# A change to a kernel

A Trainium2 kernel in Tile. Each change is traced through the code before it is run; then its result is given, and at the end why.

## The inputs

From the reference program:

~~~python
D_MODEL = 1024
BATCH = 1
SEQ = 256
DEPTH = 2
GRID_W = 64
CTX_LEN = 256
EPS = 1e-6
ROPE_BASE = 10000.0
SSM_HEADS = 16
SSM_HEAD_DIM = 64
SSM_INNER = SSM_HEADS * SSM_HEAD_DIM
SSM_GROUPS = 2
SSM_STATE = 128
SSM_CONV = 5
SSM_CHUNK = 128
SSM_CONV_DIM = SSM_INNER + 2 * SSM_GROUPS * SSM_STATE
SWA_Q_HEADS = 8
SWA_KV_HEADS = 2
SWA_HEAD_DIM = 128
SWA_WINDOW = 128
SWA_BLOCK = 128
MLA_HEADS = 8
MLA_Q_RANK = 384
MLA_KV_RANK = 256
MLA_NOPE = 128
MLA_ROPE = 64
MLA_QK = MLA_NOPE + MLA_ROPE
MLA_V = 128
MLA_Q_BLOCK = 128
N_BRANCH = 3
FFN_HIDDEN = -(-8 * D_MODEL // (3 * 256)) * 256
IN_WIDTHS = (
    SSM_CONV_DIM,
    2 * SSM_HEADS,
    SWA_KV_HEADS * SWA_HEAD_DIM,
    SWA_KV_HEADS * SWA_HEAD_DIM,
    MLA_KV_RANK,
    MLA_ROPE,
    SSM_INNER,
    SWA_Q_HEADS * SWA_HEAD_DIM,
    MLA_Q_RANK,
    N_BRANCH * D_MODEL,
)
N_KV_SPLITS = 6
KV_COLS = sum(IN_WIDTHS[:N_KV_SPLITS])
IN_COLS = sum(IN_WIDTHS)
kernel_name = 'hybrid_ssd_swa_mla_dit_block'
~~~

The reference program's inputs, by name, type and shape:

~~~text
x: float32 [1, 256, 1024]
c: float32 [1, 1024]
ctx: float32 [1, 256, 1024]
c_ctx: float32 [1024]
w_mod: float32 [2, 1024, 6144]
b_mod: float32 [2, 6144]
norm1_g: float32 [2, 1024]
norm2_g: float32 [2, 1024]
w_in: float32 [2, 1024, 7904]
ssm_conv_w: float32 [2, 5, 1536]
ssm_conv_b: float32 [2, 1536]
ssm_dt_bias: float32 [2, 2, 16]
ssm_a_log: float32 [2, 2, 16]
ssm_d: float32 [2, 16]
ssm_norm_g: float32 [2, 1024]
swa_q_norm_g: float32 [2, 128]
swa_k_norm_g: float32 [2, 128]
swa_sink: float32 [2, 8]
mla_q_lat_g: float32 [2, 384]
mla_kv_lat_g: float32 [2, 256]
w_mla_uq: float32 [2, 384, 1536]
w_mla_ukv: float32 [2, 256, 2048]
mla_q_norm_g: float32 [2, 192]
mla_k_norm_g: float32 [2, 192]
w_p_ssm: float32 [2, 1024, 1024]
w_p_swa: float32 [2, 1024, 1024]
w_p_mla: float32 [2, 1024, 1024]
w_out: float32 [2, 1024, 1024]
w_ffn_in: float32 [2, 1024, 5632]
w_ffn_out: float32 [2, 2816, 1024]
~~~

## The kernel

This version passes the check below. Parts that the changes do not touch are left out, as marked.

~~~python
# ... lines 1 to 5 stand in the diff
from concourse import mybir
F32 = mybir.dt.float32
F32R = mybir.dt.float32r
BF16 = mybir.dt.bfloat16
AF = mybir.ActivationFunctionType
ALU = mybir.AluOpType
AX = mybir.AxisListType
PSUM = bass.MemoryType.PSUM
DRAM = bass.MemoryType.DRAM
P = 128
D = 1024
KT = 8
SEQ = 256
CTX = 256
DEPTH = 2
# ... lines 21 to 25 left out
NEG = -1.0e30
# ... lines 27 to 33 stand in the diff
        self.n = 0
        self.c = es.enter_context(tc.tile_pool(name="const", bufs=1))
        self.lp = es.enter_context(tc.tile_pool(name="layer", bufs=1))
        self.sm = es.enter_context(tc.tile_pool(name="small", bufs=3))
# ... lines 38 to 43 stand in the diff
        return f"{s}_{self.n}"
    def U(self, dt=F32, name="u"):
        return self.u.tile([P, 512], dt, tag="u", name=self.nm(name))
    def S(self, shape, tag, dt=F32, bufs=None):
        return self.sm.tile(list(shape), dt, tag=tag, name=self.nm(tag), bufs=bufs)
    def PS(self, tag):
        return self.pp.tile([P, 512], F32, tag=tag, name=self.nm(tag), bufs={"mm": 4, "s": 2, "t": 2}[tag])
    def wraw(self, src, n):
        raw = self.w.tile([P, WB], F32, tag="raw", name=self.nm("raw"), bufs=3)
        self.nc.sync.dma_start(raw[:, :n], src)
        return raw
    def wsplit(self, src, n):
        nc = self.nc
        raw = self.wraw(src, n)
        hi = self.w.tile([P, WB], F32R, tag="hi", name=self.nm("hi"))
# ... lines 59 to 63 left out
        mm = self.nc.tensor.matmul
        mm(out, a[0], b[0], start=start, stop=False)
        mm(out, a[0], b[1], start=False, stop=False)
        mm(out, a[1], b[0], start=False, stop=stop)
    def hilo(self, hi, lo, src, scale=None):
        nc = self.nc
        if scale is None:
            nc.scalar.activation(hi, src, AF.Copy)
            nc.vector.tensor_tensor(lo, src, hi.bitcast(F32), ALU.subtract)
        else:
            nc.scalar.activation(hi, src, AF.Identity, scale=scale)
            nc.vector.scalar_tensor_tensor(lo, src, scale, hi.bitcast(F32), ALU.mult, ALU.subtract)
    def rsqrt(self, out, v):
        self.nc.gpsimd.tensor_tensor(out, v, self.mhalf[:, 0 : v.free_size()], ALU.pow)
    def setup(self):
# ... lines 79 to 89 left out
        self.g2 = load("g2", [P, DEPTH, KT])
# ... lines 91 to 99 left out
        th = self.S([P, KT, 2], "cth")
        self.cs = c.tile([P, KT, 2], F32, name="cs")
# ... lines 102 to 120 stand in the diff
            nc.vector.tensor_scalar(gm, o, 1.0, None, ALU.add)
# ... lines 122 to 128 stand in the diff
        hs = []
        for k in range(KT):
# ... lines 131 to 144 stand in the diff
            v = self.S([P, 2], "nv")
            nc.vector.tensor_scalar(v, st[:, 0:2], 1.0 / D, EPS, ALU.mult, ALU.add)
            rs = self.S([P, 2], "nrs")
            self.rsqrt(rs, v)
            dg = self.U(name="ndg")[:, 0:256]
            for j in range(2):
                nc.vector.tensor_scalar(dg[:, j * P : (j + 1) * P], self.ident, rs[:, j : j + 1], None, ALU.mult)
            bc = self.PS("t")
            nc.tensor.matmul(bc[:, 0:256], self.ones, dg, start=True, stop=True)
            for k in range(KT):
                t = self.U(name="nt")[:, 0:256]
                nc.vector.scalar_tensor_tensor(t, x(k, s), gm[:, k, s : s + 1], bc[:, 0:256], ALU.mult, ALU.mult)
                hi, lo = hs[k][0][:, c], hs[k][1][:, c]
# ... lines 158 to 163 stand in the diff
        hi, lo = self.wsplit(src, 1024)
        for k in range(KT):
            w = slice(k * P, (k + 1) * P)
            self.mm3(ps[:, :n], (hi[:, w], lo[:, w]), (act[k][0][:, cols], act[k][1][:, cols]), k == 0, k == KT - 1)
        return ps[:, :n]
    def lin_b(self, blocks, act, n, tts):
        pss = {tt: self.PS("mm") for tt in tts}
        k0, tot = 0, sum(b[1] for b in blocks)
        for src, nk in blocks:
            hi, lo = self.wsplit(src, nk * n)
            for tt in tts:
                for k in range(nk):
                    a = act[k0 + k]
                    c = slice(tt * P, (tt + 1) * P)
                    w = slice(k * n, (k + 1) * n)
# ... lines 179 to 184 stand in the diff
        def load(name, shape):
            t = lp.tile(list(shape), F32, tag="p_" + name, name=self.nm("p_" + name))
# ... lines 187 to 189 left out
        for name, shape in (("convw", [P, 12, 5]), ("convb", [P, 12]), ("rowp", [P, 32 + 32 + 16 + 8]),
                            ("ssm_ng", [P, KT]), ("gswa", [P, 2]), ("gmla", [P, 2]), ("glat", [P, 5])):
# ... lines 192 to 209 left out
        for i in range(2):
# ... lines 211 to 214 left out
            for key, src, w, g in (("rs", ropes, P, gr[:, i * P : (i + 1) * P]), ("rm", ropem, 64, g)):
# ... lines 216 to 222 left out
                p[key].append(t)
    def rope(self, out, x, tab, tt, nh, w, tmp):
# ... lines 225 to 230 left out
        for b in range(2):
            for a in range(2):
                o = slice(a * 2 * f + b * f, a * 2 * f + b * f + f)
                i = slice(a * 2 * f + (1 - b) * f, a * 2 * f + (1 - b) * f + f)
# ... lines 235 to 243 stand in the diff
            ps = self.PS("s")
            score(ps, nk)
            rmax = self.S([P, 1], "rmax", bufs=4)
            nc.vector.tensor_reduce(rmax, ps[:, :nk], AX.X, ALU.max)
            nm = self.S([P, 1], "nm", bufs=4)
            if sink is None:
                nc.vector.tensor_scalar(nm, rmax, -scale, None, ALU.mult)
            else:
                nc.vector.tensor_scalar(nm, rmax, -scale, sink[1], ALU.mult, ALU.min)
            pt = self.U(name="prob")
            den = self.S([P, 1], "den", bufs=4)
            nc.scalar.activation(pt[:, :nk], ps[:, :nk], AF.Exp, bias=nm, scale=scale, accum_out=den)
            if sink is not None:
                es = self.S([P, 1], "esink", bufs=4)
                nc.scalar.activation(es, nm, AF.Exp, bias=sink[0])
# ... lines 259 to 264 stand in the diff
            s = col // 2
            if s not in groups:
                groups[s] = (kts, [(self.U(F32R, "pth"), self.U(F32R, "ptl")) for _ in range(len(kts) // 2)])
# ... lines 268 to 273 stand in the diff
                self.mm3(O[:, s * 256 : s * 256 + 256], vt(k), (pts[i // 2][0][:, c], pts[i // 2][1][:, c]),
                         i == 0, i == len(kts) - 1)
        n = 256 * len(groups)
        self.hilo(yhi[:, :n], ylo[:, :n], O[:, :n])
    def ssm_inproj(self, l, h):
        nc, d, p = self.nc, self.d, self.p
        tts = range(4)
        lat = self.lat = self.lp.tile([P, 4, 320], F32, tag="lat", name=self.nm("lat"))
# ... lines 282 to 288 stand in the diff
            nc.scalar.activation(lat[:, tt, :], ps[:, 0:320], AF.Copy)
            nc.scalar.activation(sq[:, 0:256], ps[:, 0:256], AF.Square, accum_out=ssl[:, tt : tt + 1])
            nc.scalar.activation(sq[:, 256:320], ps[:, 256:320], AF.Square, accum_out=ssl[:, 4 + tt : 5 + tt])
        nc.vector.tensor_scalar(ssl[:, 0:4], ssl[:, 0:4], 1.0 / 256, EPS, ALU.mult, ALU.add)
        nc.vector.tensor_scalar(ssl[:, 4:8], ssl[:, 4:8], 1.0 / 64, EPS, ALU.mult, ALU.add)
        rsl = self.S([P, 8], "rsl", bufs=1)
        self.rsqrt(rsl, ssl)
        for tt in tts:
            nc.vector.tensor_scalar(lat[:, tt, 0:256], lat[:, tt, 0:256], rsl[:, tt : tt + 1], None, ALU.mult)
            nc.vector.tensor_scalar(lat[:, tt, 256:320], lat[:, tt, 256:320], rsl[:, 4 + tt : 5 + tt], None, ALU.mult)
# ... lines 299 to 302 left out
        nc.scalar.activation(e, e, AF.Exp, scale=-1.0)
# ... lines 304 to 316 left out
        ps = self.PS("t")
# ... lines 318 to 335 left out
        ps = self.PS("t")
# ... lines 337 to 340 left out
    def conv_tile(self, l, h, m, cols):
        nc, p = self.nc, self.p
        n = cols.stop - cols.start
        ns = n // 256
        ps = self.lin_a(self.d["w_xbc"][l, m], h, cols)
        pad = self.S([P, 2, 260], "cpad", bufs=2)
        nc.gpsimd.memset(pad[:, 0:ns, 0:2], 0.0)
        nc.gpsimd.memset(pad[:, 0:ns, 258:260], 0.0)
        nc.scalar.activation(pad[:, 0:ns, 2:258], ps.rearrange("p (s t) -> p s t", s=ns), AF.Copy)
        v = self.U(name="cv")
        v3 = v[:, :n].rearrange("p (s t) -> p s t", s=ns)
        w = p["convw"]
        nc.vector.tensor_scalar(v3, pad[:, 0:ns, 0:256], w[:, m, 0:1], p["convb"][:, m : m + 1], ALU.mult, ALU.add)
        for j in range(1, 5):
            nc.vector.scalar_tensor_tensor(v3, pad[:, 0:ns, j : j + 256], w[:, m, j : j + 1], v3, ALU.mult, ALU.add)
        th = self.U(name="cth")
# ... lines 357 to 368 stand in the diff
                for g in range(2):
                    o = (j * 2 + g) * P
                    nc.tensor.transpose(ps[:, o : o + P], self.bT[g][:, (2 * i + j) * P : (2 * i + j + 1) * P], self.ident)
# ... lines 372 to 380 stand in the diff
                    nc.tensor.transpose(ps[:, i * P : (i + 1) * P], vs[i][:, tt * P : (tt + 1) * P], self.ident)
                t = self.U(name="xs")
                nc.scalar.activation(t, ps, AF.Copy)
                self.xs[tt, g] = t
    def zproj(self, l, h, tts):
# ... lines 386 to 398 stand in the diff
            return ap.unsqueeze(2).to_broadcast([P, 8, 64])
        v8 = lambda t: t.rearrange("p (h w) -> p h w", h=8)
        bt = lambda tt: self.btok[tt // 2][:, (tt % 2) * 256 + g * P : (tt % 2) * 256 + g * P + P]
        def state(tt, dr, prev):
            xd = self.U(name="xd")
            nc.gpsimd.tensor_tensor(v8(xd), v8(self.xs[tt, g]), b64(self.wd[:, tt, dr, hs]), ALU.mult)
            ps = self.PS("s")
            nc.tensor.matmul(ps, bt(tt), xd, start=True, stop=True)
            hn = self.U(name="hst")
            if prev is None:
                nc.scalar.activation(hn, ps, AF.Copy)
# ... lines 410 to 416 left out
        hin[0, 0] = state(3, 0, hin[0, 3])
# ... lines 418 to 423 stand in the diff
            nc.tensor.matmul(ps[:, 0:P], self.bT[g][:, tc_], self.cTt[g][:, tc_], start=True, stop=True)
            cb = self.S([P, 2, P], "cb", bufs=2)
# ... lines 426 to 428 left out
            xs = self.xs[tt, g]
            nc.gpsimd.tensor_tensor(v8(xf), v8(xs), b64(self.dt[:, tt, 0, hs]), ALU.mult)
            nc.gpsimd.tensor_tensor(v8(xb), v8(xs), b64(self.dt[:, tt, 1, hs]), ALU.mult)
            yd = self.PS("s")
            for q in range(2):
                e = [self.U(name="ef"), self.U(name="eb")]
                for dr in range(2):
                    r0 = tt * 32 + dr * 16 + 8 * g + 4 * q
                    nc.scalar.dma_start(e[dr].rearrange("p (h i) -> p h i", h=4),
                                        self.scr[r0 : r0 + 4, :].partition_broadcast(P))
# ... lines 439 to 447 left out
                nc.vector.tensor_tensor(e3(e[1]), e3(e[0]), cb[:, 1].unsqueeze(1).to_broadcast([P, 4, P]), ALU.mult)
# ... lines 449 to 454 stand in the diff
            nc.vector.tensor_tensor(xs, xs, yd, ALU.add)
            for dr in range(2):
                if (dr, tt) in hin:
                    ps = self.PS("t")
                    nc.tensor.matmul(ps, self.cTt[g][:, tc_], hin[dr, tt], start=True, stop=True)
# ... lines 460 to 474 stand in the diff
        nc.vector.tensor_scalar(v[:, :n], v[:, :n], 1.0 / D, 4 * EPS, ALU.mult, ALU.add)
        rs = self.S([P, 4], "ssr", bufs=1)
        self.rsqrt(rs[:, :n], v[:, :n])
        for tt in tts:
            for g in range(2):
                nc.vector.tensor_scalar(self.z[tt, g], self.z[tt, g], rs[:, tt : tt + 1], None, ALU.mult)
        ys = []
        for m in range(KT):
            ps = self.PS("t")
            for tt in tts:
                nc.tensor.transpose(ps[:, tt * P : (tt + 1) * P], self.z[tt, m // 4][:, (m % 4) * P : (m % 4 + 1) * P], self.ident)
            yh, yl = self.U(F32R, "yh"), self.U(F32R, "yl")
            self.hilo(yh[:, : n * P], yl[:, : n * P], ps[:, : n * P], scale=p["ssm_ng"][:, m : m + 1])
            ys.append((yh, yl))
# ... lines 489 to 495 stand in the diff
        ss = self.S([P, 4, 2], "ssk", bufs=1)
        for tt in range(4):
            o = slice((tt % 2) * 256, (tt % 2) * 256 + 256)
            nc.scalar.activation(kr[tt // 2][:, o], pss[tt][:, 0:256], AF.Copy)
            sq = self.U(name="sq")
            for j in range(2):
                nc.scalar.activation(sq[:, 0:P], pss[tt][:, j * P : (j + 1) * P], AF.Square, accum_out=ss[:, tt, j : j + 1])
            self.hilo(vh[tt // 2][:, o], vl[tt // 2][:, o], pss[tt][:, 256:512])
        v = ss.rearrange("p a b -> p (a b)")
        nc.vector.tensor_scalar(v, v, 1.0 / P, EPS, ALU.mult, ALU.add)
        rs = self.S([P, 4, 2], "rsk", bufs=1)
        self.rsqrt(rs.rearrange("p a b -> p (a b)"), v)
        for i in range(2):
            x = kr[i].rearrange("p (a w) -> p a w", a=4)
            nc.vector.tensor_tensor(x, x, rs[:, 2 * i : 2 * i + 2].rearrange("p a b -> p (a b)").unsqueeze(2).to_broadcast([P, 4, P]), ALU.mult)
        ro = self.U(name="ro")
        tmp = self.U(name="rt")
        for tt in range(2):
            o = slice(tt * 256, tt * 256 + 256)
            w3 = lambda t: t[:, o].rearrange("p (h w) -> p h w", h=2)
            self.rope(w3(ro), w3(kr[0]), p["rs"][1], tt, 2, P, w3(tmp))
        self.kT = []
        for g in range(2):
            ps = self.PS("t")
            for tt in range(4):
                src = (ro if tt < 2 else kr[1])[:, (tt % 2) * 256 + g * P : (tt % 2) * 256 + g * P + P]
                nc.tensor.transpose(ps[:, tt * P : (tt + 1) * P], src, self.ident)
            kh, kl = self.U(F32R, "kTh"), self.U(F32R, "kTl")
            self.hilo(kh[:, 0:256], kl[:, 0:256], ps[:, 0:256])
# ... lines 525 to 534 stand in the diff
            qr[tt] = self.U(name="qraw")
            nc.scalar.activation(qr[tt], pss[tt], AF.Copy)
            sq = self.U(name="sq")
            nc.scalar.activation(sq, pss[tt], AF.Square)
            nc.vector.tensor_reduce(ss[:, tt, :], sq.rearrange("p (h w) -> p h w", h=4), AX.X, ALU.add)
        nt = len(tts) * 4
        v = ss.rearrange("p a b -> p (a b)")[:, :nt]
        nc.vector.tensor_scalar(v, v, 1.0 / P, EPS, ALU.mult, ALU.add)
        rs = self.S([P, 4, 4], "rsq", bufs=1)
        self.rsqrt(rs.rearrange("p a b -> p (a b)")[:, :nt], v)
        v4 = lambda t: t.rearrange("p (h w) -> p h w", h=4)
        for tt in tts:
# ... lines 547 to 552 left out
        for i in range(4):
            ps = self.PS("t")
# ... lines 555 to 557 left out
            self.hilo(qh[:, 0:256], ql[:, 0:256], ps[:, 0:256])
            if n == 512:
                self.hilo(qh[:, 256:512], ql[:, 256:512], ps[:, 256:512], scale=p["gswa"][:, 0:1])
            qT.append((qh, ql))
        vh, vl = self.vs
        kh, kl = self.kT[g]
# ... lines 564 to 570 stand in the diff
                def f(ps, nk):
                    k0 = 0 if tt < 2 else 256
                    a = (qT[i][0][:, c], qT[i][1][:, c])
                    self.mm3(ps[:, :nk], a, (kh[:, k0 : k0 + nk], kl[:, k0 : k0 + nk]), True, tt >= 2)
                    if tt < 2:
                        o = slice((1 - tt) * P, (1 - tt) * P + P)
                        nc.tensor.matmul(ps[:, o], self.identb, self.maskb[:, tt, :], start=False, stop=True)
# ... lines 578 to 587 stand in the diff
        for j in range(2):
            ps = self.PS("t")
            for tt in range(4):
                nc.tensor.transpose(ps[:, tt * P : (tt + 1) * P], self.lat[:, tt, j * P : (j + 1) * P], self.ident)
            a, b = self.U(F32R, "ckh"), self.U(F32R, "ckl")
            self.hilo(a, b, ps, scale=p["glat"][:, 3 + j : 4 + j])
            self.ckT.append((a, b))
        kro, tmp = self.U(name="kro"), self.U(name="rt")
        for tt in range(4):
            o = slice(tt * P, tt * P + 64)
            w3 = lambda t: t.unsqueeze(1)
            self.rope(w3(kro[:, o]), w3(self.lat[:, tt, 256:320]), p["rm"][1] if tt < 2 else p["gkr"][1], tt, 1, 64, w3(tmp[:, o]))
            nc.vector.tensor_copy(kro[:, tt * P + 64 : tt * P + P], kro[:, o])
        ps = self.PS("t")
        for tt in range(4):
            nc.tensor.transpose(ps[:, tt * P : (tt + 1) * P], kro[:, tt * P : (tt + 1) * P], self.ident)
# ... lines 604 to 610 stand in the diff
            cq[tt] = self.U(name="cq")
            nc.scalar.activation(cq[tt][:, 0:384], pss[tt][:, 0:384], AF.Copy)
            sq = self.U(name="sq")
            nc.scalar.activation(sq[:, 0:384], pss[tt][:, 0:384], AF.Square, accum_out=ss[:, tt : tt + 1])
        n = len(tts)
        nc.vector.tensor_scalar(ss[:, :n], ss[:, :n], 1.0 / 384, EPS, ALU.mult, ALU.add)
        rs = self.S([P, 4], "rscq", bufs=1)
        self.rsqrt(rs[:, :n], ss[:, :n])
        for tt in tts:
            nc.vector.tensor_scalar(cq[tt][:, 0:384], cq[tt][:, 0:384], rs[:, tt : tt + 1], None, ALU.mult)
        self.cqT = []
        for j in range(3):
            ps = self.PS("t")
            for tt in tts:
                nc.tensor.transpose(ps[:, tt * P : (tt + 1) * P], cq[tt][:, j * P : (j + 1) * P], self.ident)
# ... lines 626 to 635 stand in the diff
        ss = self.S([P, 4, 2], "ssk", bufs=1)
        for tt in range(4):
            o = slice((tt % 2) * 256, (tt % 2) * 256 + 256)
            pv = pss[tt].rearrange("p (h c w) -> p h c w", h=2, c=2)
            o3 = lambda t: t[:, o].rearrange("p (h w) -> p h w", h=2)
            nc.scalar.activation(o3(kr[tt // 2]), pv[:, :, 0, :], AF.Copy)
            sq = self.U(name="sq")
            for j in range(2):
                nc.scalar.activation(sq[:, 0:P], pv[:, j, 0, :], AF.Square, accum_out=ss[:, tt, j : j + 1])
            self.hilo(o3(vh[tt // 2]), o3(vl[tt // 2]), pv[:, :, 1, :])
        v = ss.rearrange("p a b -> p (a b)")
        nc.vector.tensor_scalar(v, v, 1.0 / P, EPS, ALU.mult, ALU.add)
        rs = self.S([P, 4, 2], "rsk", bufs=1)
# ... lines 649 to 653 left out
        for j in range(2):
            ps = self.PS("t")
            for tt in range(4):
                nc.tensor.transpose(ps[:, tt * P : (tt + 1) * P],
                                    kr[tt // 2][:, (tt % 2) * 256 + j * P : (tt % 2) * 256 + j * P + P], self.ident)
# ... lines 659 to 665 stand in the diff
            qr[tt] = self.U(name="qraw")
            nc.scalar.activation(qr[tt][:, 0:384], pss[tt][:, 0:384], AF.Copy)
            sq = self.U(name="sq")
            nc.scalar.activation(sq[:, 0:384], pss[tt][:, 0:384], AF.Square)
            nc.vector.tensor_reduce(ss[:, tt, 0:2], sq[:, 0:256].rearrange("p (h w) -> p h w", h=2), AX.X, ALU.add)
            nc.vector.tensor_reduce(ss[:, tt, 2:4], sq[:, 256:384].rearrange("p (h w) -> p h w", h=2), AX.X, ALU.add)
        nt = len(tts)
        nc.vector.tensor_scalar(ss[:, :nt, 0:2], ss[:, :nt, 0:2], 1.0 / P, EPS, ALU.mult, ALU.add)
        nc.vector.tensor_scalar(ss[:, :nt, 2:4], ss[:, :nt, 2:4], 1.0 / 64, EPS, ALU.mult, ALU.add)
        rs = self.S([P, 4, 4], "rsq", bufs=1)
        self.rsqrt(rs.rearrange("p a b -> p (a b)")[:, : 4 * nt], ss.rearrange("p a b -> p (a b)")[:, : 4 * nt])
        rot = {}
        for tt in tts:
# ... lines 679 to 689 left out
        for j in range(2):
            ps = self.PS("t")
# ... lines 692 to 694 left out
            self.hilo(a[:, :n], b[:, :n], ps[:, :n], scale=p["gmla"][:, 0:1])
            qT.append((a, b))
            ps = self.PS("t")
            for tt in tts:
                nc.tensor.transpose(ps[:, tt * P : (tt + 1) * P], rot[tt][:, j].rearrange("p c w -> p (c w)"), self.ident)
            a = self.U(F32R, "qR")
# ... lines 701 to 707 stand in the diff
            def vt(k):
                o = slice((k % 2) * 256 + j * P, (k % 2) * 256 + j * P + P)
                return vh[k // 2][:, o], vl[k // 2][:, o]
            def score(tt):
                c = slice(tt * P, (tt + 1) * P)
                def f(ps, nk):
                    k0 = 0 if tt < 2 else 256
                    ks = slice(k0, k0 + nk)
                    self.mm3(ps[:, :nk], (qT[j][0][:, c], qT[j][1][:, c]), (kh[:, ks], kl[:, ks]), True, False)
                    nc.tensor.matmul(ps[:, :nk], qR[j][:, c], rh[:, ks], start=False, stop=False)
# ... lines 718 to 735 stand in the diff
        for m in range(KT):
            ps = self.lin_a(self.d["w_p"][l, b, m], ys, cols)
            t = gates[m][:, :n]
            nc.vector.scalar_tensor_tensor(t, t, 1.0, ps, ALU.add, ALU.mult)
# ... lines 740 to 750 stand in the diff
            t = self.U(name="x")
# ... lines 752 to 790 stand in the diff
            self.hilo(a[:, :n], b[:, :n], merged[m][:, :n])
# ... lines 792 to 801 stand in the diff
            t = self.U(name="fg")
            nc.scalar.activation(t[:, :n], ps, AF.Tanh, scale=0.5)
            nc.vector.scalar_tensor_tensor(t[:, :n], t[:, :n], 1.0, ps, ALU.add, ALU.mult)
            ps = self.lin_a(d["w_fi"][l, 2 * i + 1], h, cols)
            nc.vector.tensor_tensor(t[:, :n], t[:, :n], ps, ALU.mult)
# ... lines 807 to 819 stand in the diff
            for nk in (8, 8, 6):
                hi, lo = self.wsplit(d["w_fo"][l, m][:, k0 * P : (k0 + nk) * P], nk * P)
                for k in range(nk):
                    w = slice(k * P, (k + 1) * P)
# ... lines 824 to 838 stand in the diff
    with ExitStack() as es:
        Kern(tc, nc, d, es).run()
def pack(i):
    f = np.float32
    L = DEPTH
    ca = np.ascontiguousarray
    o = {}
    def part(v, *lead):
        return ca(np.moveaxis(v.reshape(*lead, -1, P), -1, -2))
    def wa(w):
        n, k, m = w.shape
        return ca(w.reshape(n, k // P, P, m // P, P).transpose(0, 3, 2, 1, 4)).reshape(n, m // P, P, -1)
    def wb(w, nk):
        n, k, m = w.shape
        return ca(w.reshape(n, k // (P * nk), nk, P, m).transpose(0, 1, 3, 2, 4)).reshape(n, k // (P * nk), P, nk * m)
# ... lines 854 to 860 stand in the diff
    w = i["w_in"]
    cuts = np.cumsum([0, 1536, 32, 256, 256, 256, 64, 1024, 1024, 384, 3072])
    xbc, dt, k, v, ckv, kr, z, q, cq, gt = [w[:, :, cuts[j] : cuts[j + 1]] for j in range(10)]
    o["w_xbc"] = wa(xbc)
    o["w_ckd"] = wb(np.concatenate([ckv, kr, dt], axis=-1), 2)
    o["w_kv"] = wb(np.concatenate([k, v], axis=-1), 2)
    o["w_q"] = np.stack([wb(q[:, :, g * 512 : g * 512 + 512], 2) for g in range(2)], axis=1)
    o["w_z"] = np.stack([wb(z[:, :, g * 512 : g * 512 + 512], 2) for g in range(2)], axis=1)
    o["w_cq"] = wb(cq, 2)
    o["w_g"] = wa(gt)
    uq = i["w_mla_uq"].reshape(L, 384, 4, 2, 192)
# ... lines 872 to 896 left out
        return np.stack([c, c], axis=2).reshape(SEQ, w), np.stack([-s, s], axis=2).reshape(SEQ, w)
# ... lines 898 to 917 left out
~~~

## The check

Each version is built for the chip and then run in the instruction-level simulator with its race detector on. The run must end, and the outputs must be finite and agree with the reference within bounds. A version can fail by a data race, a semaphore race, a deadlock, NaN or inf, wrong values, a read of memory that it has not written, or a refusal by the build. The simulator fills memory that was never written with NaN and refuses most reads of bytes that still belong to an earlier tile. Tile gives a tile its slot at its first write; tiles of one tag take their slots in the order in which the code first writes them, while other ready work may be reordered; a deadlock over slots is found when the kernel is built.

## Change 1, to the kernel above

~~~diff
--- before.py
+++ after.py
@@ -1,5 +1,6 @@
 import math
 from contextlib import ExitStack
+from itertools import chain
 import numpy as np
 import concourse.bass as bass
 import concourse.tile as tile
@@ -27,7 +28,20 @@
 SWA_SCALE = 128 ** -0.5
 MLA_SCALE = 192 ** -0.5
 WB = 1024
-NU = 74
+NU = 67
+def weave(main, fill):
+    acc = 0.0
+    while True:
+        try:
+            acc += next(main) or 0
+        except StopIteration as e:
+            return e.value
+        while acc >= 1:
+            acc -= 1
+            next(fill, None)
+def drain(gen):
+    for _ in gen:
+        pass
 class Kern:
     def __init__(self, tc, nc, d, es):
         self.tc, self.nc, self.d, self.es = tc, nc, d, es
@@ -38,6 +52,7 @@
         self.w = es.enter_context(tc.tile_pool(name="wts", bufs=2))
         self.u = es.enter_context(tc.tile_pool(name="units", bufs=NU))
         self.pp = es.enter_context(tc.tile_pool(name="psum", bufs=4, space=PSUM))
+        self.nacc = es.enter_context(tc.tile_pool(name="nacc", bufs=1))
         self.dr = es.enter_context(tc.tile_pool(name="scr", bufs=1, space=DRAM))
     def nm(self, s):
         self.n += 1
@@ -102,19 +117,42 @@
         nc.scalar.activation(th, self.cT, AF.Tanh, scale=0.5)
         nc.vector.scalar_tensor_tensor(self.cs, th, 1.0, self.cT, ALU.add, ALU.mult)
         nc.vector.tensor_scalar(self.cs, self.cs, 0.5, None, ALU.mult)
+        self.crow = c.tile([P, 2, D], F32, name="crow")
+        nc.scalar.dma_start(self.crow, d["crow"].partition_broadcast(P))
+        self.junk = c.tile([P, D], BF16, name="junk")
+        for s in range(2):
+            th = self.w.tile([P, WB], F32, tag="raw", name=self.nm("raw"), bufs=3)
+            nc.scalar.activation(th, self.crow[:, s, :], AF.Tanh, scale=0.5)
+            nc.vector.scalar_tensor_tensor(th, th, 1.0, self.crow[:, s, :], ALU.add, ALU.mult)
+            nc.vector.tensor_scalar(self.crow[:, s, :], th, 0.5, None, ALU.mult)
         self.mod = [c.tile([P, 48, 2], F32, name=f"mod{l}") for l in range(DEPTH)]
         self.gm = [[c.tile([P, KT, 2], F32, name=f"gm{l}{i}") for i in range(2)] for l in range(DEPTH)]
-    def modulation(self, l, ch):
+    def mod_pe(self, l, ch):
         nc = self.nc
         ps = self.PS("t")
         for m in range(8):
-            raw = self.wraw(self.d["w_mod"][l, ch * 8 + m], 1024)
+            raw = self.wraw(self.d["w_mod0"][m], 1024)
             for k in range(KT):
                 nc.tensor.matmul(ps[:, 2 * m : 2 * m + 2], raw[:, k * P : (k + 1) * P], self.cs[:, k, :],
                                  start=(k == 0), stop=(k == KT - 1))
         o = self.mod[l][:, ch * 8 : ch * 8 + 8, :]
+        nc.vector.tensor_copy(o, ps[:, 0:16].rearrange("p (m s) -> p m s", s=2))
+        self.mod_end(l, ch)
+    def mod_dve(self, l, ch):
+        nc = self.nc
+        for m in range(8):
+            raw = self.wraw(self.d["w_modT"][l, ch * 8 + m], 1024)
+            for s in range(2):
+                nc.vector.tensor_tensor_reduce(self.junk, raw, self.crow[:, s, :], 1.0, 0.0, ALU.mult, ALU.add,
+                                               self.mod[l][:, ch * 8 + m, s : s + 1])
+            if m == 7:
+                self.mod_end(l, ch)
+            yield
+    def mod_end(self, l, ch):
+        nc = self.nc
+        o = self.mod[l][:, ch * 8 : ch * 8 + 8, :]
         b = self.bmod[:, l, ch * 8 : ch * 8 + 8].unsqueeze(2).to_broadcast([P, 8, 2])
-        nc.vector.tensor_tensor(o, ps[:, 0:16].rearrange("p (m s) -> p m s", s=2), b, ALU.add)
+        nc.vector.tensor_tensor(o, o, b, ALU.add)
         if ch in (1, 4):
             g = (self.g1 if ch == 1 else self.g2)[:, l, :].unsqueeze(2).to_broadcast([P, KT, 2])
             gm = self.gm[l][0 if ch == 1 else 1]
@@ -122,7 +160,7 @@
             nc.vector.tensor_tensor(gm, gm, g, ALU.mult)
         elif ch in (2, 5):
             nc.vector.tensor_scalar(o, o, 0.5, None, ALU.mult)
-    def norm(self, l, which, streams, x):
+    def norm(self, l, which, streams, x, accs):
         nc = self.nc
         gm = self.gm[l][which]
         sh = self.mod[l][:, which * 24 : which * 24 + 8, :]
@@ -131,14 +169,7 @@
             hs.append((self.U(F32R, "hh"), self.U(F32R, "hl")))
         for s in streams:
             c = slice(s * 256, s * 256 + 256)
-            acc = self.U(name="nacc")[:, 0:256]
-            for k in range(KT):
-                if k == 0:
-                    nc.scalar.activation(acc, x(k, s), AF.Square)
-                else:
-                    sq = self.U(name="nsq")[:, 0:256]
-                    nc.scalar.activation(sq, x(k, s), AF.Square)
-                    nc.vector.tensor_tensor(acc, acc, sq, ALU.add)
+            acc = accs[s]
             st = self.PS("t")
             for j in range(2):
                 nc.tensor.matmul(st[:, j : j + 1], acc[:, j * P : (j + 1) * P], self.ones[:, 0:1], start=True, stop=True)
@@ -158,6 +189,15 @@
                 nc.scalar.activation(hi, t, AF.Identity, bias=sh[:, k, s : s + 1])
                 nc.vector.scalar_tensor_tensor(lo, t, sh[:, k, s : s + 1], hi.bitcast(F32), ALU.add, ALU.subtract)
         return hs
+    def sq_acc(self, accs, k, s, ap):
+        nc = self.nc
+        if k == 0:
+            accs[s] = self.nacc.tile([P, 256], F32, tag=f"nacc{s}", name=self.nm("nacc"))
+            nc.scalar.activation(accs[s], ap, AF.Square)
+        else:
+            sq = self.U(name="nsq")[:, 0:256]
+            nc.scalar.activation(sq, ap, AF.Square)
+            nc.vector.tensor_tensor(accs[s], accs[s], sq, ALU.add)
     def lin_a(self, src, act, cols):
         ps = self.PS("mm")
         n = cols.stop - cols.start
@@ -179,6 +219,7 @@
                     self.mm3(pss[tt][:, :n], (a[0][:, c], a[1][:, c]), (hi[:, w], lo[:, w]),
                              k0 + k == 0, k0 + k == tot - 1)
             k0 += nk
+            yield
         return pss
     def params(self, l):
         nc, d, lp = self.nc, self.d, self.lp
@@ -235,9 +276,8 @@
                 nc.vector.tensor_tensor(tmp[:, :, o], x[:, :, i],
                                         tab[:, 1, tt, o].unsqueeze(1).to_broadcast([P, nh, f]), ALU.mult)
         nc.vector.tensor_tensor(out, out, tmp, ALU.add)
-    def attend(self, qts, scale, sink, vt, yhi, ylo):
-        nc = self.nc
-        O = self.PS("t")
+    def attend(self, qts, scale, sink, vt, yhi, ylo, fill):
+        nc = self.nc
         groups = {}
         for (score, kts, col) in qts:
             nk = len(kts) * P
@@ -259,6 +299,7 @@
                 nc.vector.tensor_tensor(den, den, es, ALU.add)
             nc.vector.reciprocal(den, den)
             nc.vector.tensor_scalar(pt[:, :nk], pt[:, :nk], den, None, ALU.mult)
+            yield fill / len(qts)
             tp = self.PS("t")
             for i in range(len(kts)):
                 nc.tensor.transpose(tp[:, i * P : (i + 1) * P], pt[:, i * P : (i + 1) * P], self.ident)
@@ -268,6 +309,7 @@
             for j, (ph, pl) in enumerate(groups[s][1]):
                 o = lambda x: x.rearrange("p (k q) -> p k q", k=2)[:, :, (col % 2) * P : (col % 2) * P + P]
                 self.hilo(o(ph), o(pl), tp[:, j * 256 : j * 256 + 256].rearrange("p (k q) -> p k q", k=2))
+        O = self.PS("t")
         for s, (kts, pts) in groups.items():
             for i, k in enumerate(kts):
                 c = slice((i % 2) * 256, (i % 2) * 256 + 256)
@@ -282,7 +324,7 @@
         dt = self.S([P, 4, 32], "dt", bufs=1)
         sq = self.U(name="sq")
         ssl = self.S([P, 8], "ssl", bufs=1)
-        pss = self.lin_b([(d["w_ckd"][l, i], 2) for i in range(4)], h, 352, tts)
+        pss = yield from self.lin_b([(d["w_ckd"][l, i], 2) for i in range(4)], h, 352, tts)
         for tt in tts:
             ps = pss[tt]
             nc.vector.tensor_tensor(dt[:, tt, :], ps[:, 320:352], p["dtb"], ALU.add)
@@ -357,12 +399,16 @@
         nc.scalar.activation(th[:, :n], v[:, :n], AF.Tanh)
         nc.vector.scalar_tensor_tensor(v[:, :n], th[:, :n], 1.0, v[:, :n], ALU.add, ALU.mult)
         return v
-    def ssm_conv(self, l, h, last):
+    def ssm_conv(self, l, h, last, fill):
         nc = self.nc
         full, lat = slice(0, 512), slice(0, 256)
-        self.bT = [self.conv_tile(l, h, 8 + g, full) for g in range(2)]
-        self.cTt = [self.conv_tile(l, h, 10 + g, lat if last else full) for g in range(2)]
-        self.btok = []
+        self.bT, self.cTt, self.btok, self.xs = [], [], [], {}
+        for g in range(2):
+            self.bT.append(self.conv_tile(l, h, 8 + g, full))
+            yield fill
+        for g in range(2):
+            self.cTt.append(self.conv_tile(l, h, 10 + g, lat if last else full))
+            yield fill
         for i in range(2):
             ps = self.PS("t")
             for j in range(2):
@@ -372,9 +418,11 @@
             t = self.U(name="btok")
             nc.scalar.activation(t, ps, AF.Copy)
             self.btok.append(t)
-        self.xs = {}
         for g in range(2):
-            vs = [self.conv_tile(l, h, 4 * g + i, full) for i in range(4)]
+            vs = []
+            for i in range(4):
+                vs.append(self.conv_tile(l, h, 4 * g + i, full))
+                yield fill
             for tt in range(4):
                 ps = self.PS("t")
                 for i in range(4):
@@ -386,13 +434,13 @@
         nc = self.nc
         self.z = {}
         for g in range(2):
-            pss = self.lin_b([(self.d["w_z"][l, g, i], 2) for i in range(4)], h, 512, tts)
+            pss = yield from self.lin_b([(self.d["w_z"][l, g, i], 2) for i in range(4)], h, 512, tts)
             for tt in tts:
                 t = self.U(name="z")
                 nc.scalar.activation(t, pss[tt], AF.Tanh, scale=0.5)
                 nc.vector.scalar_tensor_tensor(t, t, 1.0, pss[tt], ALU.add, ALU.mult)
                 self.z[tt, g] = t
-    def ssm_core(self, l, g, ytts):
+    def ssm_core(self, l, g, ytts, fill):
         nc, p = self.nc, self.p
         hs = slice(8 * g, 8 * g + 8)
         def b64(ap):
@@ -418,6 +466,7 @@
         hin[1, 1] = state(2, 1, hin[1, 2])
         hin[0, 1] = state(0, 0, hin[0, 0])
         hin[1, 0] = state(1, 1, hin[1, 1])
+        yield fill
         for tt in ytts:
             tc_ = slice(tt * P, (tt + 1) * P)
             ps = self.PS("t")
@@ -449,6 +498,8 @@
                 for i in range(4):
                     o = slice((4 * q + i) * 64, (4 * q + i) * 64 + 64)
                     c = slice(i * P, (i + 1) * P)
+                    if i == 0:
+                        yield fill / 2
                     nc.tensor.matmul(yd[:, o], mf[:, c], xf[:, o], start=True, stop=False)
                     nc.tensor.matmul(yd[:, o], e[1][:, c], xb[:, o], start=False, stop=True)
             nc.gpsimd.tensor_tensor(v8(xs), v8(xs), b64(p["dskip"][:, hs]), ALU.mult)
@@ -460,15 +511,15 @@
                     t = xf if dr == 0 else xb
                     nc.vector.tensor_tensor(v8(t), v8(ps), b64(self.efg[:, tt, dr, hs]), ALU.mult)
                     nc.gpsimd.tensor_tensor(xs, xs, t, ALU.add)
-            z = self.z[tt, g]
-            nc.vector.tensor_tensor(z, z, xs, ALU.mult)
     def ssm_out(self, tts):
         nc, p = self.nc, self.p
         ss = self.S([P, 4, 2], "ssy", bufs=1)
         for tt in tts:
             sq = self.U(name="sq")
             for g in range(2):
-                nc.scalar.activation(sq, self.z[tt, g], AF.Square, accum_out=ss[:, tt, g : g + 1])
+                z = self.z[tt, g]
+                nc.vector.tensor_tensor(z, z, self.xs[tt, g], ALU.mult)
+                nc.scalar.activation(sq, z, AF.Square, accum_out=ss[:, tt, g : g + 1])
         n = len(tts)
         v = self.S([P, 4], "ssv", bufs=1)
         nc.vector.tensor_tensor(v[:, :n], ss[:, :n, 0], ss[:, :n, 1], ALU.add)
@@ -489,7 +540,7 @@
         return ys
     def swa_kv(self, l, h):
         nc, p = self.nc, self.p
-        pss = self.lin_b([(self.d["w_kv"][l, i], 2) for i in range(4)], h, 512, range(4))
+        pss = yield from self.lin_b([(self.d["w_kv"][l, i], 2) for i in range(4)], h, 512, range(4))
         vh = [self.U(F32R, "vh") for _ in range(2)]
         vl = [self.U(F32R, "vl") for _ in range(2)]
         kr = [self.U(name="kraw") for _ in range(2)]
@@ -525,10 +576,10 @@
             self.hilo(kh[:, 256:512], kl[:, 256:512], ps[:, 256:512], scale=p["gswa"][:, 1:2])
             self.kT.append((kh, kl))
         self.vs = (vh, vl)
-    def swa_group(self, l, h, g, tts):
+    def swa_group(self, l, h, g, tts, ys, fill):
         nc, p = self.nc, self.p
         n = len(tts) * P
-        pss = self.lin_b([(self.d["w_q"][l, g, i], 2) for i in range(4)], h, 512, tts)
+        pss = yield from self.lin_b([(self.d["w_q"][l, g, i], 2) for i in range(4)], h, 512, tts)
         qr = {}
         ss = self.S([P, 4, 4], "ssq", bufs=1)
         for tt in tts:
@@ -564,7 +615,7 @@
         def vt(k):
             o = slice((k % 2) * 256 + g * P, (k % 2) * 256 + g * P + P)
             return vh[k // 2][:, o], vl[k // 2][:, o]
-        ys = []
+        yield fill
         for i in range(4):
             def score(tt):
                 c = slice(tt * P, (tt + 1) * P)
@@ -578,10 +629,9 @@
                 return f
             hd = 4 * g + i
             yh, yl = self.U(F32R, "yh"), self.U(F32R, "yl")
-            self.attend([(score(tt), (0, 1, 2, 3) if tt < 2 else (2, 3), tt) for tt in tts], SWA_SCALE,
-                        (p["sink"][:, hd : hd + 1], p["nsink"][:, hd : hd + 1]), vt, yh, yl)
+            yield from self.attend([(score(tt), (0, 1, 2, 3) if tt < 2 else (2, 3), tt) for tt in tts], SWA_SCALE,
+                        (p["sink"][:, hd : hd + 1], p["nsink"][:, hd : hd + 1]), vt, yh, yl, fill)
             ys.append((yh, yl))
-        return ys
     def mla_prep(self, l, h, tts):
         nc, p = self.nc, self.p
         self.ckT = []
@@ -604,7 +654,7 @@
         kh, kl = self.U(F32R, "krh"), self.U(F32R, "krl")
         self.hilo(kh, kl, ps)
         self.kr = (kh, kl)
-        pss = self.lin_b([(self.d["w_cq"][l, i], 2) for i in range(4)], h, 384, tts)
+        pss = yield from self.lin_b([(self.d["w_cq"][l, i], 2) for i in range(4)], h, 384, tts)
         cq = {}
         ss = self.S([P, 4], "sscq", bufs=1)
         for tt in tts:
@@ -626,10 +676,10 @@
             a, b = self.U(F32R, "cqh"), self.U(F32R, "cql")
             self.hilo(a[:, : n * P], b[:, : n * P], ps[:, : n * P], scale=p["glat"][:, j : j + 1])
             self.cqT.append((a, b))
-    def mla_pair(self, l, hp, tts):
+    def mla_pair(self, l, hp, tts, ys, fill):
         nc, p = self.nc, self.p
         n = len(tts) * P
-        pss = self.lin_b([(self.d["w_ukv"][l, hp], 2)], self.ckT, 512, range(4))
+        pss = yield from self.lin_b([(self.d["w_ukv"][l, hp], 2)], self.ckT, 512, range(4))
         vh = [self.U(F32R, "vh") for _ in range(2)]
         vl = [self.U(F32R, "vl") for _ in range(2)]
         kr = [self.U(name="kraw") for _ in range(2)]
@@ -659,7 +709,7 @@
             kh, kl = self.U(F32R, "kTh"), self.U(F32R, "kTl")
             self.hilo(kh, kl, ps, scale=p["gmla"][:, 1:2])
             kT.append((kh, kl))
-        pss = self.lin_b([(self.d["w_uq"][l, hp][:, 0:768], 2), (self.d["w_uq"][l, hp][:, 768:1152], 1)], self.cqT, 384, tts)
+        pss = yield from self.lin_b([(self.d["w_uq"][l, hp][:, 0:768], 2), (self.d["w_uq"][l, hp][:, 768:1152], 1)], self.cqT, 384, tts)
         qr = {}
         ss = self.S([P, 4, 4], "ssq", bufs=1)
         for tt in tts:
@@ -701,7 +751,7 @@
             nc.scalar.activation(a[:, :n], ps[:, :n], AF.Copy)
             nc.vector.tensor_tensor(a[64:128, :n], ps[64:128, :n], a[64:128, :n].bitcast(F32), ALU.subtract)
             qR.append(a)
-        ys = []
+        yield fill
         for j in range(2):
             kh, kl = kT[j]
             rh, rl = self.kr
@@ -718,18 +768,16 @@
                     nc.tensor.matmul(ps[:, :nk], qR[j][0:64, c], rl[0:64, ks], start=False, stop=True)
                 return f
             yh, yl = self.U(F32R, "yh"), self.U(F32R, "yl")
-            self.attend([(score(tt), (0, 1, 2, 3) if tt < 2 else (2, 3), tt) for tt in tts], MLA_SCALE, None, vt, yh, yl)
+            yield from self.attend([(score(tt), (0, 1, 2, 3) if tt < 2 else (2, 3), tt) for tt in tts], MLA_SCALE, None, vt, yh, yl, fill)
             ys.append((yh, yl))
-        return ys
-    def gates(self, l, b, h, cols):
+    def gates(self, l, b, h, cols, out):
         n = cols.stop - cols.start
-        out = []
         for m in range(KT):
             ps = self.lin_a(self.d["w_g"][l, b * 8 + m], h, cols)
             t = self.U(name="gate")
             self.nc.scalar.activation(t[:, :n], ps, AF.Tanh, scale=0.5)
             out.append(t)
-        return out
+            yield
     def branch(self, l, b, ys, gates, merged, cols):
         nc = self.nc
         n = cols.stop - cols.start
@@ -740,11 +788,13 @@
             if merged is not None:
                 mg = merged[m][:, :n]
                 nc.vector.tensor_tensor(mg, mg, t, ALU.add)
-        return gates if merged is None else merged
-    def residual(self, l, ps, ch, m, src, dst, streams):
+            yield
+    def residual(self, l, ps, ch, m, src, dst, streams, accs):
         for s in streams:
             self.nc.vector.scalar_tensor_tensor(dst(m, s), ps[:, s * 256 : s * 256 + 256], self.mod[l][:, ch * 8 + m, s : s + 1],
                                                 src(m, s), ALU.mult, ALU.add)
+            if accs is not None:
+                self.sq_acc(accs, m, s, dst(m, s))
     def load_x(self):
         xs = []
         for k in range(KT):
@@ -752,39 +802,43 @@
             self.nc.scalar.dma_start(t, self.d["xT"][:, k, :])
             xs.append(t)
         return lambda k, s: xs[k][:, s * 256 : s * 256 + 256]
-    def layer(self, l, x):
+    def layer(self, l, x, accs):
         nc, d = self.nc, self.d
         last = l == DEPTH - 1
         cols = slice(0, 256) if last else slice(0, 512)
         n = cols.stop
         tts = range(2) if last else range(4)
         streams = (0,) if last else (0, 1)
-        self.params(l)
-        h = self.norm(l, 0, (0, 1), x)
-        self.ssm_inproj(l, h)
-        self.ssm_conv(l, h, last)
-        self.zproj(l, h, tts)
+        if l == 0:
+            self.params(l)
+        h = self.norm(l, 0, (0, 1), x, accs)
+        gt = [[], [], []]
+        drain(self.ssm_inproj(l, h))
+        fill = chain(self.zproj(l, h, tts), self.swa_kv(l, h), self.gates(l, 0, h, cols, gt[0]))
+        weave(self.ssm_conv(l, h, last, 0.3), fill)
         for g in range(2):
-            self.ssm_core(l, g, tts)
-        gt = self.gates(l, 0, h, cols)
+            weave(self.ssm_core(l, g, tts, 2.0), fill)
+        drain(fill)
         ys = self.ssm_out(tts)
-        merged = self.branch(l, 0, ys, gt, None, cols)
-        for ch in ((2, 3, 4, 5) if l == 0 else (2, 3)):
-            self.modulation(l, ch)
-        self.swa_kv(l, h)
+        merged = gt[0]
+        fill = chain(self.branch(l, 0, ys, gt[0], None, cols), self.gates(l, 1, h, cols, gt[1]))
         ys = []
         for g in range(2):
-            ys += self.swa_group(l, h, g, tts)
-        gt = self.gates(l, 1, h, cols)
-        merged = self.branch(l, 1, ys, gt, merged, cols)
-        self.mla_prep(l, h, tts)
-        for ch in ((0, 1) if l == 0 else (4, 5)):
-            self.modulation(1, ch)
-        gt = self.gates(l, 2, h, cols)
+            weave(self.swa_group(l, h, g, tts, ys, 1.6), fill)
+        drain(fill)
+        fill = chain(self.branch(l, 1, ys, gt[1], merged, cols), self.gates(l, 2, h, cols, gt[2]))
         ys = []
+        weave(self.mla_prep(l, h, tts), fill)
         for hp in range(4):
-            ys += self.mla_pair(l, hp, tts)
-        merged = self.branch(l, 2, ys, gt, merged, cols)
+            weave(self.mla_pair(l, hp, tts, ys, 1.6), fill)
+        drain(fill)
+        if l == 0:
+            mod = chain(self.mod_dve(0, 2), self.mod_dve(0, 4), self.mod_dve(0, 3), self.mod_dve(0, 5),
+                        *[self.mod_dve(1, ch) for ch in (1, 0, 2, 4, 3, 5)])
+        else:
+            mod = iter(())
+        for _ in self.branch(l, 2, ys, gt[2], merged, cols):
+            next(mod, None)
         mg = []
         for m in range(KT):
             a, b = self.U(F32R, "mgh"), self.U(F32R, "mgl")
@@ -792,10 +846,13 @@
             mg.append((a, b))
         if l == 0:
             x = self.load_x()
+        accs = {}
         for m in range(KT):
             ps = self.lin_a(d["w_o"][l, m], mg, cols)
-            self.residual(l, ps, 2, m, x, x, streams)
-        h = self.norm(l, 1, streams, x)
+            self.residual(l, ps, 2, m, x, x, streams, accs)
+            next(mod, None)
+            next(mod, None)
+        h = self.norm(l, 1, streams, x, accs)
         acts = []
         for i in range(HT):
             ps = self.lin_a(d["w_fi"][l, 2 * i], h, cols)
@@ -807,13 +864,17 @@
             a, b = self.U(F32R, "ah"), self.U(F32R, "al")
             self.hilo(a[:, :n], b[:, :n], t[:, :n])
             acts.append((a, b))
-        lat, ctx = [], []
+            next(mod, None)
+            next(mod, None)
+            next(mod, None)
+        drain(mod)
+        if not last:
+            self.params(l + 1)
+        xo, accs = x, None
         if l == 0:
-            lat = [self.U(name="xl") for _ in range(4)]
-            ctx = [self.U(name="xc") for _ in range(4)]
-            xo = lambda k, s: (lat, ctx)[s][k // 2][:, (k % 2) * 256 : (k % 2) * 256 + 256]
-        else:
-            xo = x
+            xl = [[self.U(name="xl") for _ in range(4)] for _ in range(2)]
+            xo = lambda k, s: xl[s][k // 2][:, (k % 2) * 256 : (k % 2) * 256 + 256]
+            accs = {}
         for m in range(KT):
             ps = self.PS("mm")
             k0 = 0
@@ -824,15 +885,19 @@
                     a = acts[k0 + k]
                     self.mm3(ps[:, :n], (hi[:, w], lo[:, w]), (a[0][:, :n], a[1][:, :n]), k0 + k == 0, k0 + k == HT - 1)
                 k0 += nk
-            self.residual(l, ps, 5, m, x, xo, streams)
-        return xo
+            self.residual(l, ps, 5, m, x, xo, streams, accs)
+        return xo, accs
     def run(self):
         self.setup()
         x = self.load_x()
-        for ch in (1, 0):
-            self.modulation(0, ch)
+        accs = {}
+        for s in range(2):
+            for k in range(KT):
+                self.sq_acc(accs, k, s, x(k, s))
+        drain(self.mod_dve(0, 1))
+        self.mod_pe(0, 0)
         for l in range(DEPTH):
-            x = self.layer(l, x)
+            x, accs = self.layer(l, x, accs)
         for k in range(KT):
             self.nc.sync.dma_start(self.d["out"][:, k, :], x(k, 0))
 def trace(tc, nc, d):
@@ -854,7 +919,9 @@
     xc = np.concatenate([i["x"][0], i["ctx"][0]], axis=0)
     o["xT"] = ca(xc.T.reshape(KT, P, 512).transpose(1, 0, 2))
     o["cT"] = ca(np.stack([i["c"][0], i["c_ctx"]], axis=-1).reshape(KT, P, 2).transpose(1, 0, 2))
-    o["w_mod"] = wa(i["w_mod"])
+    o["w_mod0"] = wa(i["w_mod"][0:1, :, 0:1024])[0]
+    o["w_modT"] = ca(i["w_mod"].transpose(0, 2, 1)).reshape(L, 48, P, D)
+    o["crow"] = ca(np.stack([i["c"][0], i["c_ctx"]]))
     o["b_mod"] = ca(part(i["b_mod"], L).transpose(1, 0, 2))
     o["g1"] = ca(part(i["norm1_g"], L).transpose(1, 0, 2))
     o["g2"] = ca(part(i["norm2_g"], L).transpose(1, 0, 2))
~~~

### Trace

1. The hunks in order, without judgement.
- `chain` is imported. `NU` goes 74 to 67. `weave` and `drain` are added.
- New pool `nacc`, bufs=1, tags `nacc0` and `nacc1`, [P, 256] F32.
- `setup`: `crow` [P, 2, 1024] F32 and `junk` [P, 1024] BF16; three-slot tag `raw` is borrowed for `th`.
- Modulation splits into `mod_pe`, `mod_dve` (VectorE `tensor_tensor_reduce`) and `mod_end`.
- `norm` takes ready sums from `sq_acc`.
- `lin_b` becomes a generator that yields after each weight block, holding its `mm` PSUM tiles.
- `attend` yields before its transposes; `O` (tag `t`) is now taken after them.
- `ssm_inproj`, `ssm_conv`, `zproj`, `ssm_core`, `swa_kv`, `swa_group`, `mla_prep`, `mla_pair`, `gates` and `branch` become generators. The `z` times `xs` product moves to `ssm_out`.
- `layer` weaves these; `params(l + 1)` moves before `w_fo`. `run` builds the first sums. `pack` adds `w_mod0`, `w_modT`, `crow`.

2. SBUF space. Seven units of 512 fp32 are removed: 7 × 2048 = 14336 bytes per partition. Added: `crow` 8192, `junk` 2048, `nacc` 2 × 1024 = 2048, total 12288. The change shrinks use by 2048 bytes, so space cannot newly run out.

3. `crow` set-up. The loop gives (tanh(c/2)+1)·c·0.5 = silu(c), the same formula as `self.cs`. Closed.

4. `mod_dve` layout. `w_modT[l, ch*8+m]` is [P, D], with partition = output column within the tile and free = input feature. The product with `crow` summed over the free dimension gives that column of `mod`. `mod_pe` uses `w_mod0[m]` from columns 0:1024, and it is called only with l=0, ch=0. `junk` is BF16, but the sum lands in F32 `self.mod`. Both inputs are SBUF tiles, which VectorE may read. How the builder treats the eight positional arguments is not printed, and nothing is concluded from it.

5. `sq_acc`. `accs[s]` is first written by Square at k=0 and read by the adds for k=1..7. In `norm` it feeds `st`. With one slot per tag, the next `nacc0` tile (at `w_o`, m=0) comes after the reads in the first `norm`, in code order. Closed.

6. PSUM tags. `PS` gives `{"mm": 4, "s": 2, "t": 2}`, eight banks in all, unchanged. `lin_a` begins `ps = self.PS("mm")`; `lin_b` begins `pss = {tt: self.PS("mm") for tt in tts}`, four tiles when tts is range(4). Previously `lin_b` finished and its caller evacuated the tiles before another `mm` user was traced. Question: can a `lin_a` now fall between two blocks of one `lin_b`?

7. Cases where `lin_b` is the main generator. Its bare `yield` reaches `acc += next(main) or 0`, adding 0. Remaining acc is below 1 after the inner loop, so no fill step is issued there. The `swa_group`, `mla_prep` and `mla_pair` projections are therefore uninterrupted. That half of the question closes on `or 0`.

8. The case where `lin_b` is in the fill: `fill = chain(self.zproj(...), self.swa_kv(...), self.gates(...))`, then `weave(self.ssm_conv(l, h, last, 0.3), fill)`. In layer 0, tts = range(4). `ssm_inproj` was drained, so its four `mm` tiles can be evacuated. Counting acc at each conv yield:
- conv 1 to 3 (m=8, 9, 10): about 0.3, 0.6, 0.9, no fill.
- conv 4 (m=11): 1.2, so `next(fill)` starts `zproj` g=0. It takes four `mm` tiles and block 0 writes all four with start=True. It yields; acc is 0.2.
- Then `ssm_conv` makes `btok` on tag `t`, and conv 5, 6, 7 (m=0, 1, 2): 0.5, 0.8, 1.1. Only after conv 7 does the next fill step trace block 1.
- Blocks 2 and 3 follow later still.

9. Slots at that point. All four `mm` slots belong to `zproj`'s `pss`. Their readers are `nc.scalar.activation(t, pss[tt], AF.Tanh, scale=0.5)` and the following `scalar_tensor_tensor`, traced only after `lin_b` returns, that is, after block 3. Conv 5's `lin_a` first-writes a fifth `mm` tile, so its matmul cannot start until one of those readers is done.

10. Could the scheduler escape by running `zproj` blocks 1 to 3 first, since they write tiles that already hold slots? They need weights. `wsplit` takes `hi` from pool `wts`, `bufs=2`, and `lin_a` and `lin_b` share that tag. First writes within the tag follow code order: conv 5, conv 6, conv 7, then block 1. Conv 5's `hi` takes one slot and conv 6's the other (earlier ones drain). Neither is released, because their matmuls wait for `mm`. Conv 7's `hi` waits for conv 5's. Block 1's `hi` comes behind conv 7's and waits too.

11. The cycle closes: conv 5's matmul → `mm` slot → `z` evacuation → blocks 1 to 3 → `hi` slot of block 1 → `hi` of conv 7 → release of conv 5's `hi` → conv 5's matmul. No other instruction frees an `mm` or a `hi` slot; the `t` and `s` tags and the units play no part. A reordering of ready work does not help, since nothing in the ring is ready.

12. The remaining places, briefly. In `ssm_core` the main side uses only `s` and `t`, so fill `lin_b` meets no foreign `mm` there. `ssm_out` now reads `self.xs[tt, g]` after both groups, and those tiles stay live. Unit count near `ssm_core` g=0: h 16, B/C/btok 6, xs 8, z 8, kv 8, one gate and six states make 53, plus about five working tiles, under 67. Some allocations are in lines left out. In `attend`, `O` asked for after the `tp` tiles leaves the pressure on `t` as it was, since its first write already stood after them.

13. Weighing. Steps 8 to 11 give a slot cycle in layer 0, present on every schedule. It would be met while the kernel is being built, before any value is computed. No earlier fault was found. The forecast is a deadlock over the `mm` and `hi` slots between `ssm_conv` and `zproj`.

Verdict before the run: it deadlocks (chance of passing: 4 in 100).

### Result

The version deadlocked.

~~~text
DeadlockException: Deadlock detected!
Tile p_convw_2053_9867 (needed by I-9868, InstDMACopy from kernel.py::228) is waiting for a slot of tag 'p_convw' of pool 'layer' (bufs=1); all of that tag's slots are held by p_convw_45_303.
Tile p_convb_2054_9869 (needed by I-9870, InstDMACopy from kernel.py::228) is waiting for a slot of tag 'p_convb' of pool 'layer' (bufs=1); all of that tag's slots are held by p_convb_46_305.
Tile p_rowp_2055_9871 (needed by I-9872, InstDMACopy from kernel.py::228) is waiting for a slot of tag 'p_rowp' of pool 'layer' (bufs=1); all of that tag's slots are held by p_rowp_47_307.
Tile p_ssm_ng_2056_9873 (needed by I-9874, InstDMACopy from kernel.py::228) is waiting for a slot of tag 'p_ssm_ng' of pool 'layer' (bufs=1); all of that tag's slots are held by p_ssm_ng_48_309.
Tile p_gswa_2057_9875 (needed by I-9876, InstDMACopy from kernel.py::228) is waiting for a slot of tag 'p_gswa' of pool 'layer' (bufs=1); all of that tag's slots are held by p_gswa_49_311.
Tile p_gmla_2058_9877 (needed by I-9878, InstDMACopy from kernel.py::228) is waiting for a slot of tag 'p_gmla' of pool 'layer' (bufs=1); all of that tag's slots are held by p_gmla_50_313.
Tile p_glat_2059_9879 (needed by I-9880, InstDMACopy from kernel.py::228) is waiting for a slot of tag 'p_glat' of pool 'layer' (bufs=1); all of that tag's slots are held by p_glat_51_315.
Tile mm_175_887 (needed by I-894, InstMatmult from kernel.py::80) is waiting for a slot of tag 'mm' of pool 'psum' (bufs=4); all of that tag's slots are held by mm_164_839, mm_165_840, mm_166_841, mm_167_842.
Tile cpad_193_1006 (needed by I-1007, InstMemset from kernel.py::389) is waiting for a slot of tag 'cpad' of pool 'small' (bufs=2); all of that tag's slots are held by cpad_179_918, cpad_186_962.
Tile hi_191_978 (needed by I-980, InstActivation from kernel.py::75) is waiting for a slot of tag 'hi' of pool 'wts' (bufs=2); all of that tag's slots are held by hi_177_890, hi_184_934.
[cut]
~~~

## Trying a fix

Steps 8 to 11: `mm_164` to `mm_167` are `zproj`'s four tiles, `mm_175` is conv 5's; `hi_177` and `hi_184` block `hi_191`. Convolution needs free PSUM: idle tag `s`. Likewise, `mla_pair` 0 overfills units before `branch` 1 starts: `yield KT` runs it earlier; `NU` 68 adds room.

~~~diff
--- before.py
+++ after.py
@@ -29,5 +29,5 @@
 MLA_SCALE = 192 ** -0.5
 WB = 1024
-NU = 67
+NU = 68
 def weave(main, fill):
     acc = 0.0
@@ -199,6 +199,6 @@
             nc.scalar.activation(sq, ap, AF.Square)
             nc.vector.tensor_tensor(accs[s], accs[s], sq, ALU.add)
-    def lin_a(self, src, act, cols):
-        ps = self.PS("mm")
+    def lin_a(self, src, act, cols, tag="mm"):
+        ps = self.PS(tag)
         n = cols.stop - cols.start
         hi, lo = self.wsplit(src, 1024)
@@ -385,5 +385,5 @@
         n = cols.stop - cols.start
         ns = n // 256
-        ps = self.lin_a(self.d["w_xbc"][l, m], h, cols)
+        ps = self.lin_a(self.d["w_xbc"][l, m], h, cols, "s")
         pad = self.S([P, 2, 260], "cpad", bufs=2)
         nc.gpsimd.memset(pad[:, 0:ns, 0:2], 0.0)
@@ -655,4 +655,5 @@
         self.hilo(kh, kl, ps)
         self.kr = (kh, kl)
+        yield KT
         pss = yield from self.lin_b([(self.d["w_cq"][l, i], 2) for i in range(4)], h, 384, tts)
         cq = {}
~~~

Convolutions no longer wait for `zproj`'s `mm` tiles. In `mla_pair` 0, h 16, merged 8, gates 8, ys 16, preparation 12, values 4, `kraw` 2 and keys 4 made 70 units; finishing `branch` 1 frees 24. The 68th unit costs 2048 bytes, exactly the space the change had saved. Left-out temporaries near pair 1, counted at up to 68 units, and the untested `tensor_tensor_reduce` remain the risks; a pass is more likely than not. Chance of passing: 66 in 100.

The patched version passed the check.

The build completed and the check passed, so the PSUM ring is gone; the patched version was not run on a chip. The patch cures it and keeps the convolution interleaving. `yield KT` and `NU = 68` were never tested alone, so no run shows which of them was needed. The count of 70 is not a set of units live at once: the two `kraw` units are read for the last time before the second pair of keys is written. `yield KT` traces `branch` 1 before the `w_cq` projection: it no longer fills the pairs, and the eight gates fill only pairs 0 and 1.

## Why change 1 failed

The check states the deciding rule: tiles of one tag are first written in code order, each into one of a fixed number of slots. A wait for a slot closes into a ring when the holder's release needs work that itself waits, in code order, for a slot behind the waiting work. Here the release of the `mm` slots needed blocks 1 to 3 of `zproj`, whose `hi` tiles stood behind those of conv 5 to 7. Before the change no generator stood between `lin_b` and the reads of its tiles: it traced all its blocks and its caller evacuated the results before another `mm` tile was asked for.

On a chip. The build stops while the instructions are being ordered, so no program exists and nothing reaches a chip.

The trace in hindsight. The forecast was right. Steps 8 to 11 decided it and hold: the yield counts 1.2, 0.5, 0.8 and 1.1 recount correctly, and the message shows that ring. The `p_` tiles at its head are those of `params(l + 1)`: they wait for layer 0's tables, whose readers stand behind the ring, and the patched version keeps that call where it is. Step 2's 12288 bytes against 14336 recount too.

Step 12's 53 units rest partly on left-out lines and cover only `ssm_core`. The trace never formed the peak in the attention phases under `NU = 67`. The runs do not isolate it, because the patched version raised the limit and moved `branch` 1 in the same try. The printed lines do give a count for layer 0 in `mla_pair` 0: h 16, merged 8, gates 8, ys 16, preparation 12, values 4, keys 4 and the four `qraw` units make 72 before the pair's first fill step. That is more than 67, and more than 68 without `yield KT`, so the changed version held a second fault behind the first.

Step 4 left open how the builder takes `tensor_tensor_reduce` with a full-width `junk`. The patched version keeps that form and passes, so the build and the simulator accept it.

To carry over. When a generator yields while holding every slot of a tag, list what is traced before it resumes. If that work first-writes the same tag and also takes slots of another tag that the suspended work needs, follow the first-write order of both tags for a cycle.
